# A change to a kernel

A Trainium2 kernel in raw Bass. Each change is traced through the code before it is run; then its result is given, and at the end why.

## The inputs

From the reference program:

~~~python
D_MODEL = 1024
BATCH = 1
SEQ = 256
DEPTH = 1
HEAD_DIM = 64
RWKV_HEADS = 12
RWKV_WIDTH = RWKV_HEADS * HEAD_DIM
DECAY_LORA = 64
ICLR_LORA = 64
GATE_LORA = 128
ATTN_GROUPS = ((128, 1), (512, 4), (2048, 16))
HEADS_PER_GROUP = 4
ATTN_HEADS = HEADS_PER_GROUP * len(ATTN_GROUPS)
ATTN_WIDTH = ATTN_HEADS * HEAD_DIM
ATTN_OUT_WIDTH = HEADS_PER_GROUP * HEAD_DIM
ATTN_BLOCK = 128
ROPE_THETA = 10000.0
D_FF = -(-8 * D_MODEL // (3 * 256)) * 256
SHIFT_WIDTH = 3 * RWKV_WIDTH + DECAY_LORA + ICLR_LORA + GATE_LORA
IN_WIDTH = SHIFT_WIDTH + 3 * ATTN_WIDTH + 2 * D_MODEL
NORM_EPS = 1e-6
GN_EPS = 64e-5
DEPTH_2 = 2
HEAD_DIM_2 = D_MODEL // 16
NSA_HEADS = 8
NSA_KV_GROUPS = 2
FOX_HEADS = 4
MOBA_HEADS = 4
MIX_WIDTH = (NSA_HEADS + FOX_HEADS + MOBA_HEADS) * HEAD_DIM_2
ROPE_DIM = HEAD_DIM_2 // 4
ROPE_THETA_2 = 500000.0
CMP_LEN = 32
CMP_STRIDE = 16
CMP_HIDDEN = 4 * HEAD_DIM_2
SLC_LEN = 64
SLC_TOPN = 8
WIN = 512
MOBA_BLOCK = 256
MOBA_TOPK = 3
QBLOCK = 128
def setup_inputs(seed=0):
    out = dict(first_inputs(seed))
    for name, value in second_inputs(seed + 1).items():
        if name != "x":
            out[name + "_2"] = value
    return out
def setup_inputs(seed=0):
    import zlib
    import numpy as np
    out = dict(_drawn_inputs(seed))
    spreads = {}
    factors = {'g_post_mix': 3.297,
     'w2': 8.0,
     'k_k': 3.583,
     'k_a': 2.856,
     'lnx_w': 4.956,
     'lnx_b': 8.0,
     'g_pre_ffn': 2.757,
     'g_post_ffn': 4.017,
     'norm_g_2': 3.259,
     'b_ada_2': 5.547,
     'fox_fbias_2': 64.0,
     'cmp_pos_2': 6.478}
    for name, (base, spread) in spreads.items():
        noise = np.random.default_rng([zlib.crc32(name.encode()), seed]).standard_normal(out[name].shape)
        drawn = base * np.exp(spread * noise) if base else spread * noise
        out[name] = __import__('jax').numpy.asarray(drawn.astype(out[name].dtype))
    for name, factor in factors.items():
        out[name] = (out[name] * factor).astype(out[name].dtype)
    return out
~~~

## The kernel

This version passes the check below. Parts that the changes do not touch are left out, as marked.

~~~python
import math
from contextlib import ExitStack
import numpy as np
import concourse.bass as bass
from concourse import mybir
F32 = mybir.dt.float32
F32R = mybir.dt.float32r
I32 = mybir.dt.int32
ACT = mybir.ActivationFunctionType
ALU = mybir.AluOpType
AX = mybir.AxisListType
P = 128
D = 1024
S = 256
NT = S // P
KD = D // P
FF = 2816
FC = FF // 256
# ... lines 19 to 27 left out
SLOT = 4096
# ... lines 29 to 44 left out
def columns(widths):
    at, out = 0, {}
    for name, w in widths:
        out[name] = (at, w)
        at += w
    return out, at
# ... lines 51 to 54 left out
IN2_WIDTHS = (512, 512, 512, 512, 512, 284)
# ... lines 56 to 112 left out
def k_tiles(w):
    kdim, n = w.shape
    return np.ascontiguousarray(np.asarray(w).reshape(kdim // P, P, n).transpose(1, 0, 2).reshape(P, -1))
def chunked(w, width=512):
    return np.stack([k_tiles(w[:, j:j + width]) for j in range(0, w.shape[1], width)])
def by_tile(w):
    return np.stack([np.concatenate([k_tiles(w[:, j + n * P:j + (n + 1) * P]) for n in range(4)], 1) for j in range(0, w.shape[1], 512)])
# ... lines 120 to 122 left out
def layout(inp):
# ... lines 124 to 140 left out
    first = np.concatenate([shift, q, k, v[:, :512]], 1)
    in2 = []
    for l in range(LAYERS):
        w = g["w_in_2"][l]
        nq = w[:, :512].reshape(D, 2, 4, HD).transpose(0, 2, 1, 3).reshape(D, 512)
        part = lambda a, b: w[:, a:b]
        chunks = [
            np.concatenate([part(512, 640), part(640, 768), part(768, 896), part(1024, 1152)], 1),
            nq,
            part(1304, 1816),
            part(2076, 2588),
# ... lines 152 to 158 stand in the diff
    down = [g["w_ffn_out"][0]] + [g["ffn_w2_2"][l, f] for l in range(LAYERS) for f in range(2)]
    up = [w.reshape(D, 2, FC, 256).transpose(2, 0, 1, 3).reshape(FC, KD, P, 512).transpose(0, 2, 1, 3).reshape(FC, P, SLOT) for w in up]
    down = [w.reshape(FC, 2, P, D).transpose(0, 2, 1, 3).reshape(FC, P, 2 * D) for w in down]
# ... lines 162 to 183 left out
G_LAYER = G_FFN1 + FC
MIX2_CHUNKS = 7
IN2_ORDER = (0, 4, 5, 1, 2, 3)
PER_LAYER = 2 * FC + MIX2_CHUNKS
class Steps:
    def __init__(self, engine, sem):
        self.engine, self.sem, self.base, self.n = engine, sem, 0, 0
# ... lines 191 to 193 left out
    def settle(self):
        self.engine.wait_ge(self.sem, self.base + self.n)
def wait(engine, sem, value):
    if isinstance(value, int) and value <= 0:
        return
    engine.wait_ge(sem, value)
def build(nc, T, out):
    with ExitStack() as ctx:
# ... lines 202 to 209 left out
        hT = sb("hT", [P, KD, S])
        ring = sb("ring", [P, 2, SLOT])
        ring_down = sb("ring_down", [P, 2, 2 * D])
        with nc.sbuf_tensor("scratch_split", [P, 3072], F32R) as scratch_split:
# ... lines 214 to 218 left out
        with nc.sbuf_tensor("row_split", [P, D], F32R) as row_split:
# ... lines 220 to 233 left out
        mx, nb, rs, ri = (sb(n, [P, 24]) for n in ("mx", "neg_max", "row_sum", "row_scale"))
        c2_row = sb("c2_row", [P, D])
        sums = sb("ada_sums", [P, 2, 4])
        ARENA = 24064
        with nc.sbuf_tensor("split", [P, 18432], F32R) as split:
            pass
        arena = sb("arena", [P, ARENA])
        h_hi, h_lo = (split[:, a:a + 2048].rearrange("p (k n) -> p k n", k=KD) for a in (0, 2048))
# ... lines 242 to 245 left out
        bank = [psum[:, b, :] for b in range(8)]
        early = side = ring_down[:].rearrange("p b n -> p (b n)")
        lora = early[:, 0:2 * RW]
        def K(name, a=0, b=None):
            if name in EARLY_AT:
                at, w = EARLY_AT[name]
                return early[:, at + a:at + (w if b is None else b)]
            at, w = CONST_AT[name]
            return const[:, at + a:at + (w if b is None else b)]
# ... lines 255 to 260 left out
        def places(start, *widths):
            out = []
            for w in widths:
                out.append(arena[:, start:start + w])
                start += w
            assert start <= ARENA, start
            return out
# ... lines 268 to 288 left out
        xn_flat = xn[:].rearrange("p t n -> p (t n)")
        kk = xn_flat[:, 0:1536]
# ... lines 291 to 304 left out
        h1_hi, h1_lo = (split[:, a:a + 2048].rearrange("p (k n) -> p k n", k=KD) for a in (5120, 7168))
        piece = [(scratch_split[:, 0:1024], scratch_split[:, 1024:2048]), (scratch_split[:, 2048:3072], row_split[:]), (split[:, 9216:10240], split[:, 16384:17408])]
        gate_raw = [row[:, j * S:(j + 1) * S] for j in range(4)] + [cos2[:], sin2[:], raw_all[:, 512:512 + S], scratch[:, 2568:2568 + S]]
        ada_slot = arena[:, 19712:23808].rearrange("p (b n) -> p b n", b=4)
# ... lines 309 to 318 stand in the diff
        gh = gh.rearrange("p (h n) -> p h n", h=2)
# ... lines 320 to 326 stand in the diff
        ident = K("ident")
        s_params, s_const, s_x, s_lora, s_layers, s_c = (sem(n + "_loaded") for n in ("params", "const", "x", "lora", "layers", "c"))
        slot_full = [sem("slot0_full"), sem("slot1_full")]
        down_full = [sem("down0_full"), sem("down1_full")]
        ada_used = sem("ada_used")
        w_high, w_low, piece_used = sem("w_high"), sem("w_low"), sem("piece_used")
# ... lines 333 to 346 left out
        cm_full = sem("cm_full")
        cm_evac = sem("cm_evac")
# ... lines 349 to 352 left out
        tm_full = sem("tm_full")
# ... lines 354 to 361 left out
        ht_act = sem("ht_act")
        ht_dve = sem("ht_dve")
        ht_plain = sem("ht_plain")
        row_full = sem("row_full")
        row_ready = sem("row_ready")
# ... lines 367 to 466 left out
        def full_count(g, more=0):
            return 16 * (g // 2 + 1) + 8 * more
# ... lines 469 to 480 left out
        T2, Q2, R2 = tiles(["rope2", "copy", "rope2", "rope2"] + ["rope2"] * 4 + ["copy"] * 4 + ["rope2"] * 4,
# ... lines 482 to 487 stand in the diff
        def since(base, k):
            return base + max(k, 0)
        def behind(base, k):
            return base + k if k > 0 else 0
        UNITS = []
# ... lines 493 to 505 left out
        S_BANK, T_BANK, O_BANK = ((2, 3), (0, 1)), (4, 5), (6, 7)
# ... lines 507 to 509 left out
        def _(sp):
            sp.dma_start(params[:], T["params"]).then_inc(s_params, 16)
            released = [None, None]
            def load(g, src, release):
                if released[0]:
                    wait(sp, *released[0])
                n = src.shape[-1]
                sp.dma_start(ring[:, g % 2, 0:n], src).then_inc(slot_full[g % 2], 16)
                released[:] = [released[1], release]
            def ffn_split(g, f, done=None):
                up, dn = 2 * FC * f, FC * f
                def step(c, i=0):
                    sp.wait_ge(up_low, up + 2 * (c - 1) + 2 * i)
                    sp.dma_start(ring[:, (g + c) % 2], T["up"][FC * f + c + i]).then_inc(slot_full[(g + c) % 2], 16)
# ... lines 524 to 552 left out
            def late_row(r):
                wait(sp, apart_used, r - 3)
                sp.dma_start(late_tile[r % 4], T["ada"][r // 4, :, (r % 4) * D:(r % 4 + 1) * D]).then_inc(apart_full[r % 4], 16)
            for c in range(9):
# ... lines 557 to 560 left out
                if c == 1:
                    sp.dma_start(early[:, 0:EARLY_N], T["early"]).then_inc(s_lora, 16)
                    sp.wait_ge(c_ready, 1)
                    sp.dma_start(c2_row[:], T["c_2"].broadcast_to([P, D])).then_inc(s_c, 16)
# ... lines 565 to 569 left out
            sp.dma_start(c_late, T["c"].broadcast_to([P, D])).then_inc(s_c, 16)
# ... lines 571 to 587 left out
            for l in range(LAYERS):
                g = G_LAYER + PER_LAYER * l
                ffn_split(g, 1 + 2 * l)
# ... lines 591 to 597 stand in the diff
                        sp.dma_start(side, T["cmp1"][2 * l + 1]).then_inc(side_loaded, 16)
                        sp.wait_ge(apart_used, 32 + 4 * ADA_PER_FFN * (2 * l + 2))
# ... lines 600 to 610 left out
            sp.wait_ge(s_out, 16 * NT)
        @block.tensor
        def _(pe):
            mm = pe.matmul
            def chunk(g, more=0):
                pe.wait_ge(slot_full[g % 2], full_count(g, more))
                return up_slot(g)
# ... lines 618 to 623 left out
            def gate_row(n, column, part=range(KD)):
                if part[0] == 0:
                    wait(pe, fin_read, 4 * n)
# ... lines 627 to 708 left out
            def tile(table, base, j, w, dst=None):
                wait(pe, cm_evac, since(base, j - 1))
                n = j % 4
                for k in range(KD):
                    last = mm(bank[4 + j % 2][:, 0:S] if dst is None else dst, w[:, k * 512 + n * P:k * 512 + n * P + P], hT[:, k, :],
                              start=(k == 0), stop=(k == KD - 1))
                last.then_inc(cm_full, 1)
            def rotate(table, base, rbase, j):
                kind, q, r, _ = table[j]
                if r is None:
                    return
                pe.wait_ge(cm_evac, base + j + 1)
                wait(pe, rope_used, since(rbase, r - 1))
                mm(bank[6 + r % 2][:, 0:S], K(kind), raw[:, q % 3, 1:S + 1], start=True, stop=True).then_inc(rope_full, 1)
            def first_projection():
                def split_of(j):
                    pe.wait_ge(w_low, j)
                    return piece[j % 3]
                w = chunk(G_MIX1)
                for j in range(len(T1)):
                    wait(pe, cm_evac, since(0, j - 1))
# ... lines 730 to 733 left out
                    else:
                        hi, lo = split_of(j)
# ... lines 736 to 740 left out
                    last.then_inc(cm_full, 1)
# ... lines 742 to 748 left out
                for p in range(32, 38):
                    width, deep, b, k0 = (512, 2, 0, 2 * (p - 32)) if p < 36 else (256, 4, 2, 4 * (p - 36))
                    hi, lo = split_of(p)
                    if p == 32:
                        pe.wait_ge(kn_clamped, 1)
                    for t in range(NT):
                        rows, dst = slice(t * P, (t + 1) * P), bank[b + t][:, 0:width]
# ... lines 756 to 760 left out
                        if k == KD - 1:
                            last.then_inc(tm_full, 1)
                    if p < 35:
# ... lines 764 to 774 stand in the diff
                for t in range(NT):
                    for h, w in enumerate((w0, side)):
                        for k in range(KD):
                            last = mm(bank[2 * t + h], lhs(k, t), w[:, k * 512:(k + 1) * 512], start=(k == 0), stop=(k == KD - 1))
                        last.then_inc(bank_full, 1)
            def early_gate(j):
                if j % 4 == 0:
                    early_gate.w = chunk(G_GATES + j // 4)
                if j != 1:
                    pe.wait_ge(cm_evac, CM_G + j)
                tile(TG, CM_G, j, early_gate.w, bank[3 if j == 1 else 0][:, 0:S])
            def attention1():
                def heads(i):
                    return [((4 * g + i) // 2, half(i % 2), (4 * g + i) * HD) for g in range(3)]
                def qk(i):
                    wait(pe, s1_max, i)
# ... lines 791 to 801 left out
                for i in range(4):
                    pe.wait_ge(s1_prob, i + 1)
                    wait(pe, s1_tr, 3 * i)
# ... lines 805 to 822 left out
            def rwkv():
# ... lines 824 to 900 left out
                def outputs(ps, lp):
                    scores, vkb = scores_of[ps % 2], vkbs[ps % 2]
                    for kind in range(3):
                        for h in range(2):
                            for e in range(2):
                                for r in range(2):
                                    m, rows = 4 * lp + 2 * h + e, half(r)
# ... lines 908 to 916 left out
                def tail(ps):
# ... lines 918 to 930 left out
                    for kind in range(3):
                        for lp in range(2):
                            for c, z, t in ((0, 0, None), (1, 0, 128), (2, 128, 256)):
                                for e in range(2):
                                    m = 4 * lp + 2 * (c // 2) + e
                                    rows, b = half(c % 2), bank[c % 2][half(e)]
# ... lines 937 to 971 left out
                pe.wait_ge(cm_evac, CM_G + 8)
# ... lines 973 to 991 left out
            def merge():
                w = chunk(G_GATES + 4)
                pe.wait_ge(cm_evac, CM_G + 16)
                for n in range(16):
# ... lines 996 to 999 left out
                    wait(pe, ym_read, n - 1)
# ... lines 1001 to 1007 left out
            def mixer2(l):
                n = 3 + 3 * l
# ... lines 1010 to 1035 stand in the diff
                for j in range(16):
                    for i, src in enumerate((cmp_side, side)):
                        for h in range(2):
                            q = slice(32 * (2 * i + h), 32 * (2 * i + h) + 32)
# ... lines 1040 to 1051 stand in the diff
                        mm(bank[3][half(e), 0:16], NOW("cmp_w2", h * HD, (h + 1) * HD), gh[:, h, e * 16:(e + 1) * 16],
                           start=(h == 0), stop=(h == 1), skip_group_check=True)
                for h in range(2):
                    last = mm(bank[3][:, 64:128], ghrep[:, h], NOW("cmp_w2", (2 + h) * HD, (3 + h) * HD),
                              start=(h == 0), stop=(h == 1), skip_group_check=True)
                last.then_inc(cmp2_full, 1)
                pe.wait_ge(lf_ready, l + 1)
# ... lines 1059 to 1069 stand in the diff
                    for j in range(4):
                        for e in range(2):
# ... lines 1072 to 1079 stand in the diff
                        pe.wait_ge(f_ready, l + 1)
                    if p == 1:
                        pe.wait_ge(cpt_ready, l + 1)
                    if p == 10:
                        pe.wait_ge(cm_out, qbase + Q2)
                    for qs, ks, at in ((slice(0, P), slice(0, P), 0), (slice(P, S), slice(0, S), P)):
                        width = ks.stop - ks.start
# ... lines 1087 to 1098 left out
                def turn(p):
                    for e in range(2):
                        u = 2 * p + e
# ... lines 1102 to 1108 stand in the diff
                    first = p == 0 or UNITS[2 * p - 2][0] != pair
                    final = LAST_OF_PAIR[pair] == p
                    dst = bank[O_BANK[pair % 2]]
                    if first:
                        wait(pe, o_ready, behind(8 * l, pair - 1))
# ... lines 1114 to 1119 left out
                    for a, b, t in ((0, S, 0), (P, S, 1)):
                        for e in range(2):
                            u, vc = (2 * p + e) % 4, UNITS[2 * p + e][4]
                            src = pt[:, u, 0:S] if t == 0 else pt[:, u, S:S + P]
# ... lines 1124 to 1139 stand in the diff
                    if i == 2:
                        rotate(T2, base, rbase, 15)
                        pe.wait_ge(cm_evac, base + 16)
                    if i == 3:
                        pe.wait_ge(rope_used, rbase + R2)
# ... lines 1145 to 1159 left out
            pe.wait_ge(row_ready, 1)
# ... lines 1161 to 1172 left out
        def _(act):
# ... lines 1174 to 1249 left out
            def channel_major(table, base, qbase, part=range(64)):
                for j, (kind, q, _, dest) in enumerate(table):
                    if j not in part:
                        continue
                    act.wait_ge(cm_full, base + j + 1)
                    if q is not None:
                        wait(act, cm_out, since(qbase, q - 2))
                        dest = raw[:, q % 3, 1:S + 1]
                    f(dest, bank[4 + j % 2][:, 0:S], ACT.Sigmoid if kind == "sigmoid" else ACT.Copy).then_inc(cm_evac, 1)
                    if table is T1 and j == KK_ROOT:
                        act.wait_ge(kn_clamped, 1)
                        f(norm_kk, norm_kk, ACT.Sqrt).then_inc(kn_sqrt, 1)
                    if table is T1:
                        high_piece(j + 3)
# ... lines 1264 to 1299 left out
            def rwkv():
# ... lines 1301 to 1337 left out
                for ps in range(PAIRS // 2):
                    beside = ps < PAIRS // 2 - 1
                    for j in range(len(LEVELS)):
                        for lp in range(2):
                            q = (ps * len(LEVELS) + j) * 2 + lp
                            act.wait_ge(w_full, q + 1)
                            wait(act, p_full, q - 1)
                            f(inv_w[:, 4 * lp:4 * lp + 4].rearrange("p m n -> p (m n)"), bank[lp][:, 0:S], ACT.Copy).then_inc(w_ready, 1)
# ... lines 1346 to 1351 left out
                    for lp in range(2):
                        act.wait_ge(nw_full, 2 * ps + lp + 1)
                        f(nw[:, 4 * lp:4 * lp + 4].rearrange("p m n -> p (m n)"), bank[lp], ACT.Copy, scale=-1.0).then_inc(nw_ready, 1)
# ... lines 1355 to 1357 left out
                    for step, z in ((0, 0), (1, 128)):
                        act.wait_ge(m_full, 2 * ps + step + 1)
                        f(state[:, :, step + 1], bank[1 - step][:, z:z + 128].rearrange("p (w n) -> p w n", w=2), ACT.Copy).then_inc(m_ready, 1)
                    act.wait_ge(yc_full, ps + 1)
                    f(ymix[:, ps * 512:(ps + 1) * 512].rearrange("p (w r n) -> p r w n", r=2, n=C),
                      psum[:, 2:4, 0:S].rearrange("p r (w n) -> p r w n", n=C), ACT.Copy).then_inc(pass_done, 1)
                for j in range(8):
                    f(sig[:, j * S:(j + 1) * S], gate_raw[j], ACT.Sigmoid)
                channel_major(TG, CM_G, 0, (8,))
                act.wait_ge(gn_dve, 2)
# ... lines 1368 to 1378 stand in the diff
                f(ftmp[:, 16:24], ftmp[:, 8:16], ACT.Exp).then_inc(fx_exp, 1)
                act.wait_ge(fx_exp, l + 1)
# ... lines 1381 to 1387 stand in the diff
                    act.wait_ge(s_max, U + i + 1)
# ... lines 1389 to 1398 stand in the diff
                f(cpt, bank[0][:, 0:S], ACT.Copy).then_inc(cpt_ready, 1)
                channel_major(T2, base, qbase, (14,))
                exps(1)
                channel_major(T2, base, qbase, (15,))
                for i in range(2, NP + 4):
                    if i < NP:
                        exps(i)
                    if 2 <= i < NP + 2:
                        p = i - 2
                        act.wait_ge(t_full, 2 * (U + p) + 2)
                        wait(act, pv_full, behind(U, p - 1))
                        f(pt[:, (2 * p + 1) % 4], bank[T_BANK[1]][:, 0:384], ACT.Copy).then_inc(t_ready[1], 1)
                    for pair, p in LAST_OF_PAIR.items():
                        if p + 4 == i:
                            act.wait_ge(pv_full, U + p + 1)
                            f(o2[:, pair * S:(pair + 1) * S], bank[O_BANK[pair % 2]][:, 0:S], ACT.Copy).then_inc(o_ready, 1)
# ... lines 1415 to 1419 left out
            act.wait_ge(ht_act, 1)
            act.wait_ge(ht_dve, 1)
            f(h1_hi, hT[:], ACT.Copy).then_inc(w_high, 1)
# ... lines 1423 to 1426 left out
            for i in range(4):
                act.wait_ge(tm_full, i + 1)
                a, b = ((0, 512), (512, 768))[i // 2]
                f(v1[:, i % 2, a:b], bank[i][:, 0:b - a], ACT.Copy).then_inc(tm_ready, 1)
# ... lines 1431 to 1434 left out
            act.wait_ge(cm_evac, CM_G + 9)
# ... lines 1436 to 1460 left out
        def _(dve):
# ... lines 1462 to 1620 left out
            def low_piece(j):
                c, n = (j // 4, j % 4) if j < 36 else (9, j - 36)
                hi, lo = piece[j % 3]
                dve.wait_ge(w_high, j)
                tt(lo, ring[:, (G_MIX1 + c) % 2, n * D:(n + 1) * D], hi.bitcast(F32), ALU.subtract).then_inc(w_low, 1)
            def kk_norms(j):
# ... lines 1627 to 1634 left out
                if j in KK_INVERTED:
                    dve.wait_ge(kn_sqrt, 1)
                    part = norm_kk[:, KK_INVERTED.index(j) * 512:KK_INVERTED.index(j) * 512 + 512]
                    dve.reciprocal(part, part).then_inc(kn_rec, 1)
            def channel_major(table, base, qbase, rbase, part=range(64)):
                for j, (kind, q, r, dest) in enumerate(table):
                    if j not in part:
                        continue
                    if table is T1:
                        low_piece(j + 3)
                    if kind == "shift":
                        dve.wait_ge(cm_pre, q + 1)
                        stt(dest, pre[:, q % 3], PR("mu", j, j + 1), raw[:, q % 3, 1:S + 1], ALU.mult, ALU.add).then_inc(cm_out, 1)
                    elif r is not None:
                        sin = K("sin1") if kind == "rope1" else sin2[:]
                        if kind == "rope2":
                            dve.wait_ge(trig_ready, 1)
                        dve.wait_ge(rope_full, rbase + r + 1)
                        tt(rot[:, r % 2], bank[6 + r % 2][:, 0:S], sin, ALU.mult).then_inc(rope_used, 1)
                        dve.wait_ge(rope_used, rbase + r + 1)
                        dve.wait_ge(cm_pre, qbase + q + 1)
                        tt(dest, rot[:, r % 2], pre[:, q % 3], ALU.add).then_inc(cm_out, 1)
                    if table is T1:
                        if j % 2:
                            ada_beside(j // 2)
                        kk_norms(j)
            def masked_max(dst, scores, mask, out):
                return dve.tensor_tensor_reduce(out=dst, in0=scores, in1=mask, scale=1.0, scalar=-3e38, op0=ALU.add, op1=ALU.max, accum_out=out)
# ... lines 1663 to 1687 left out
            def rwkv():
# ... lines 1689 to 1738 left out
                for ps in range(PAIRS // 2):
# ... lines 1740 to 1778 left out
                    for lp in range(2):
                        gt = krs[ps % 2][lp][:, :, 1].rearrange("p h (r n) -> p r h n", r=2)
# ... lines 1781 to 1798 left out
            def merge():
                dve.wait_ge(cm_evac, CM_G + 16)
                for n in range(16):
# ... lines 1802 to 1804 left out
                    else:
                        j = n - 8
                        wait(dve, ym_ready, j - 1)
# ... lines 1808 to 1817 left out
            def mod_rest(l):
# ... lines 1819 to 1821 left out
                v(stt(mod_scale[:, 1:3], mod3[:, 1:3, 1], 1.0, NOW("norm_g", KD, 3 * KD).rearrange("p (s k) -> p s k", s=2), ALU.add, ALU.mult))
                v(ts(mod_gate[:, 2], mod3[:, 2, 2], 0.5, None, ALU.mult))
                dve.tensor_copy(mod_gate[:, 1], mod3[:, 1, 2]).then_inc(mod_ready, 1)
# ... lines 1825 to 1831 stand in the diff
                for i in range(2):
                    for par in range(2):
                        h = half(par)
                        for g in range(2):
                            z = cm2[h, i * S:(i + 1) * S] if g == par else bank[i][h, 0:S]
                            pos = NOW("cmp_pos", 16 * i, 16 * i + 16)[h]
                            for jh in range(2):
                                zz = z.rearrange("p (r j q) -> p j r q", j=8, q=2)[:, :, jh:jh + 15, par]
                                last = tt(zb[h, i, 8 * jh:8 * jh + 8, g, 0:15], zz, pos[:, 8 * jh:8 * jh + 8].unsqueeze(2).broadcast_to([HD, 8, 15]), ALU.add)
# ... lines 1841 to 1846 stand in the diff
                v.settle()
# ... lines 1848 to 1853 stand in the diff
                v.settle()
                v(dve.reciprocal(g2sig, g2sig))
# ... lines 1856 to 1865 left out
                for h in range(2):
                    last = dve.tensor_copy(ghrep[:, h].rearrange("p (g r c) -> p g r c", g=2, r=4),
                                           bank[3][:, P + 64 + 32 * h:P + 96 + 32 * h].rearrange("p (g c) -> p g c", g=2).unsqueeze(2).broadcast_to([P, 2, 4, 16]))
# ... lines 1869 to 1874 stand in the diff
                tt(vblk, bank[3][:, 64:128].unsqueeze(1).broadcast_to([P, 8, HD]), K("cmp_block").unsqueeze(2).broadcast_to([P, 8, HD]),
                   ALU.mult).then_inc(cmp_ready, 1)
# ... lines 1877 to 1883 stand in the diff
                    v(tt(csm4[:, :, 4 * e:4 * e + 4], bank[e][:, 0:128].rearrange("p (t h c) -> p t h c", t=2, h=4),
                         K("cmp_add").rearrange("p (t c) -> p t c", t=2).unsqueeze(2).broadcast_to([P, 2, 4, 16]), ALU.add))
# ... lines 1886 to 1889 left out
                tt(csm3, csm3, cst[:, 0:16].unsqueeze(2).broadcast_to([P, 16, 16]), ALU.subtract).then_inc(cs_sub, 1)
# ... lines 1891 to 1901 left out
                tt(csm3, csm3, cst[:, 48:64].unsqueeze(2).broadcast_to([P, 16, 16]), ALU.mult).then_inc(cs_prob, 1)
                def maxima(i):
                    dve.wait_ge(s_full, U + i + 1)
                    wait(dve, t_full, 2 * behind(U, i - 2))
                    dve.memset(mx[:, 16:17], 0.0)
# ... lines 1907 to 1914 stand in the diff
                    c = 4 * (i % 3)
# ... lines 1916 to 1919 left out
                    else:
                        v(dve.reciprocal(ri[:, 12 + c:16 + c], rs[:, c:c + 4]))
# ... lines 1922 to 1927 stand in the diff
                channel_major(T2, base, qbase, rbase, (13,))
                maxima(1)
                channel_major(T2, base, qbase, rbase, (14, 15))
                for i in range(2, NP + 2):
# ... lines 1932 to 1937 left out
                    wait(dve, pv_full, behind(U, p - 1))
                    dve.tensor_copy(pt[:, (2 * p) % 4], bank[T_BANK[0]][:, 0:384]).then_inc(t_ready[0], 1)
# ... lines 1940 to 1949 left out
            stt(mod_scale[:, 0], mod3[:, 0, 1], 1.0, PR("g_norm", 0, KD), ALU.add, ALU.mult).then_inc(mod_ready, 1)
            dve.wait_ge(mod_ready, 1)
            modulate(0, 0, False)
            dve.wait_ge(w_high, 1)
            tt(h1_lo, hT[:], h1_hi.bitcast(F32), ALU.subtract).then_inc(w_low, 1)
# ... lines 1955 to 1999 left out
        def _(pool):
            g = Steps(pool, pool_step)
            tt, ts = pool.tensor_tensor, pool.tensor_scalar
            def channel_major(table, base, qbase, part=range(64)):
                for j, (kind, q, _, _) in enumerate(table):
                    if q is None or j not in part:
                        continue
                    pool.wait_ge(cm_evac, base + j + 1)
                    wait(pool, cm_out, since(qbase, q - 2))
                    if kind == "shift":
                        tt(pre[:, q % 3], raw[:, q % 3, 0:S], raw[:, q % 3, 1:S + 1], ALU.subtract).then_inc(cm_pre, 1)
                    else:
                        if kind == "rope2":
                            pool.wait_ge(trig_ready, 1)
                        cos = K("cos1") if kind == "rope1" else cos2[:]
                        tt(pre[:, q % 3], raw[:, q % 3, 1:S + 1], cos, ALU.mult).then_inc(cm_pre, 1)
                    if table is T1 and j == KK_SQUARED:
                        pool.wait_ge(kk0_ready, 1)
                        tt(norm_kk, kk, kk, ALU.mult).then_inc(sq_ready, 1)
                    if table is T1 and j == KK_DONE:
                        pool.wait_ge(kn_rec, 3)
                        tt(kk, kk, norm_kk, ALU.mult).then_inc(kk_ready, 1)
# ... lines 2022 to 2032 left out
            def rwkv():
# ... lines 2034 to 2064 left out
                def first(ps):
# ... lines 2066 to 2113 left out
            for l in range(LAYERS):
                add(2 + 3 * l)
                channel_major(T2, CM_2 + 16 * l, Q1 + Q2 * l, range(14))
                for p in range(NP):
                    if p == 1:
                        channel_major(T2, CM_2 + 16 * l, Q1 + Q2 * l, range(14, 16))
                    pool.wait_ge(r_scale, NP * l + p + 1)
# ... lines 2121 to 2127 stand in the diff
                add(4 + 3 * l)
# ... lines 2129 to 2140 left out
~~~

## The check

Each version is built for the chip and then run in the instruction-level simulator with its race detector on. The run must end, and the outputs must be finite and agree with the reference within bounds. A version can fail by a data race, a semaphore race, a deadlock, NaN or inf, wrong values, a read of memory that it has not written, or a refusal by the build. The simulator fills memory that was never written with NaN and refuses most reads of bytes that still belong to an earlier tile.

## Change 1, to the kernel above

~~~diff
--- before.py
+++ after.py
@@ -152,7 +152,7 @@
             np.concatenate([part(896, 1024), part(1152, 1280), part(1816, 2072)], 1),
             np.concatenate([part(2588, 2844), part(1280, 1304), part(2072, 2076)], 1),
         ]
-        in2.append(np.concatenate([k_tiles(c) for c in chunks], 1))
+        in2.append(np.concatenate([by_tile(c)[0] if i in (1, 2, 3) else k_tiles(c) for i, c in enumerate(chunks)], 1))
     w_out2 = g["w_out_2"].copy()
     w_out2[:, :512] = g["w_out_2"][:, :512].reshape(LAYERS, 2, 4, HD, D).transpose(0, 2, 1, 3, 4).reshape(LAYERS, 512, D)
     up = [g["w_ffn_in"][0]] + [g["ffn_w13_2"][l, f] for l in range(LAYERS) for f in range(2)]
@@ -309,10 +309,13 @@
         posf, ang, turns, pos_i, late0, late1, c_late = places(19968, S, S, S, S, D, D, D)
         late_tile = [late0, late1, xn[:, 0], xn[:, 1]]
         pos_i = pos_i.bitcast(I32)
-        (cm2, v2, gh, ghrep, kcmp, vblk, csm, cpt, f_pos, f_neg, g2sig, ftmp, cst, gt) = places(
-            0, 4096, 1592, 64, 256, 16, 512, 256, 256, 256, 256, 48, 48, 64, P)
-        o2 = arena[:, 12288:14336]
-        pb, pt = places(14336, 6 * 384, 4 * 384)
+        cm2, v2, pb_last = places(12288, 4096, 1592, 384)
+        gt, = places(23808, P)
+        vblk, csm, cpt, f_pos, f_neg, ghrep, gh, kcmp, g2sig, ftmp, cst = (
+            xn_flat[:, a:a + w] for a, w in columns(tuple(enumerate((512, 256, 256, 256, 256, 256, 64, 16, 48, 48, 64))))[0].values())
+        o2, pt = places(6144, 2048, 4 * 384)
+        pb = [arena[:, 10240 + b * 384:10240 + (b + 1) * 384] for b in range(5)] + [pb_last]
+        piece2 = [(split[:, a:a + 1024], split[:, a + 1024:a + 2048]) for a in (4096, 6144, 8192)]
         zb, lf8 = places(18432, 1024, 256)
         v2 = v2.rearrange("p (t n) -> p t n", t=NT)
         zb = zb.rearrange("p (i j g c) -> p i j g c", i=2, j=16, g=2)
@@ -320,7 +323,6 @@
         ghrep = ghrep.rearrange("p (h n) -> p h n", h=2)
         vblk = vblk.rearrange("p (h n) -> p h n", h=8)
         lf8 = lf8.rearrange("p (t n) -> p t n", t=2)
-        pb = pb.rearrange("p (b n) -> p b n", b=6)
         pt = pt.rearrange("p (b n) -> p b n", b=4)
         g2sig = g2sig.rearrange("p (t n) -> p t n", t=2)
         cmp_side = arena[:, 19712:23808]
@@ -482,6 +484,9 @@
                            [cm2[:, j * S:(j + 1) * S] for j in range(16)])
         KK_SCALED, KK_SQUARED, KK_SUMMED, KK_CLAMPED, KK_ROOT, KK_INVERTED, KK_DONE = 13, 14, 17, 19, 20, (23, 25, 27), 29
         CM_G, CM_2 = len(T1), len(T1) + len(TG)
+        PIECES2 = 20
+        def low_at(l, p):
+            return 37 + (PIECES2 + 1) * l + 2 + p
         DONE_MIX1, DONE_FFN1, DONE_A, DONE_MIX2, DONE_B, PER_LAYER_DONE = 0, 4, 7, 10, 14, 10
         def split_index(n):
             return n - 1 - (n - 1) // 3
@@ -591,7 +596,7 @@
                 g += FC
                 for c, part in enumerate(IN2_ORDER):
                     a, w = IN2_AT[part], 8 * IN2_WIDTHS[part]
-                    used = (cm_full, 48 + 16 * l + 4 * (part + 1)) if part < 4 else (tm_full, 4 + 4 * l + 2 * (part - 3))
+                    used = (w_low, low_at(l, 4 * c - 1)) if c else (cm_full, 48 + 16 * l + 4)
                     load(g + c, T["in2"][l, :, a:a + w], used)
                     if c == 1:
                         sp.wait_ge(down_done, FC * (2 + 2 * l))
@@ -764,11 +769,6 @@
                         last.then_inc(piece_used, 1)
                     if p == 32:
                         rotate(T1, 0, 0, len(T1) - 1)
-            def token_half(w, width, b, t):
-                for k in range(KD):
-                    last = mm(bank[b][:, 0:width], hT[:, k, t * P:(t + 1) * P], w[:, k * width:(k + 1) * width],
-                              start=(k == 0), stop=(k == KD - 1))
-                last.then_inc(tm_full, 1)
             def project(g, lhs, sides):
                 w0 = chunk(g)
                 pe.wait_ge(side_loaded, 16 * sides)
@@ -1010,26 +1010,53 @@
                 g = G_LAYER + PER_LAYER * l + FC
                 base, qbase, rbase, U = CM_2 + 16 * l, Q1 + Q2 * l, R1 + R2 * l, NP * l
                 wait_ht(n)
-                def tiles_of(part, w, *js):
+                def split_of(p):
+                    pe.wait_ge(w_low, low_at(l, p))
+                    return piece2[p % 3]
+                def tiles_of(*js):
                     for j in js:
-                        tile(T2, base, j, w)
+                        wait(pe, cm_evac, since(base, j - 1))
+                        hi, lo = split_of(j + 4)
+                        dst = bank[4 + j % 2][:, 0:S]
+                        for k in range(KD):
+                            c = slice(k * P, (k + 1) * P)
+                            mm(dst, hi[:, c], h_hi[:, k], start=(k == 0), stop=False, skip_group_check=True)
+                            mm(dst, hi[:, c], h_lo[:, k], start=False, stop=False, skip_group_check=True)
+                            last = mm(dst, lo[:, c], h_hi[:, k], start=False, stop=(k == KD - 1), skip_group_check=True)
+                        last.then_inc(cm_full, 1)
                         if j % 4:
                             rotate(T2, base, rbase, j - 1)
-                w = chunk(g + IN2_ORDER.index(0))
-                tiles_of(0, w, 0, 1, 2, 3)
-                w = chunk(g + IN2_ORDER.index(4))
-                token_half(w, 512, 4, 0)
-                rotate(T2, base, rbase, 3)
-                token_half(w, 512, 5, 1)
-                pe.wait_ge(row_ready, n + 1)
+                def token_piece(p, width, b):
+                    hi, lo = split_of(p)
+                    for t in range(NT):
+                        rows, dst = slice(t * P, (t + 1) * P), bank[b + t][:, 0:width]
+                        for kk in range(2):
+                            k, c = 2 * (p % 4) + kk, slice(kk * width, (kk + 1) * width)
+                            mm(dst, h_hi[:, k, rows], hi[:, c], start=(k == 0), stop=False, skip_group_check=True)
+                            mm(dst, h_lo[:, k, rows], hi[:, c], start=False, stop=False, skip_group_check=True)
+                            last = mm(dst, h_hi[:, k, rows], lo[:, c], start=False, stop=(k == KD - 1), skip_group_check=True)
+                        if p % 4 == 3:
+                            last.then_inc(tm_full, 1)
+                    if p % 4 < 3:
+                        last.then_inc(piece_used, 1)
+                w = chunk(g)
+                for j in range(4):
+                    tile(T2, base, j, w)
+                    if j:
+                        rotate(T2, base, rbase, j - 1)
                 pe.wait_ge(cm_out, qbase + 1)
                 for i in range(2):
                     last = mm(bank[i][:, 0:S], K("swap"), cm2[:, i * S:(i + 1) * S], start=True, stop=True)
                 last.then_inc(swap_full, 1)
-                w = chunk(g + IN2_ORDER.index(5))
+                pe.wait_ge(cm_evac, base + 4)
+                for p in range(4):
+                    token_piece(p, 512, 4)
+                    if p == 0:
+                        rotate(T2, base, rbase, 3)
                 pe.wait_ge(rope_used, rbase + 3)
-                for t in range(NT):
-                    token_half(w, IN2_WIDTHS[5], 6 + t, t)
+                for p in range(4, 8):
+                    token_piece(p, IN2_WIDTHS[5], 6)
+                pe.wait_ge(row_ready, n + 1)
                 pe.wait_ge(side_loaded, 16 * (2 * l + 2))
                 pe.wait_ge(cmp_loaded, 16 * (l + 1))
                 pe.wait_ge(zb_ready, l + 1)
@@ -1040,12 +1067,11 @@
                             last = mm(bank[2][q, 0:P], zb[:, i, j].rearrange("p g c -> p (g c)"), src[:, j * S + h * P:j * S + h * P + P],
                                       start=(j == 0), stop=(j == 15), skip_group_check=True)
                 last.then_inc(cmp_full, 1)
-                w = chunk(g + IN2_ORDER.index(1))
                 pe.wait_ge(tm_ready, 4 + 4 * l + 4)
-                tiles_of(1, w, 4)
+                tiles_of(4)
                 pe.wait_ge(gelu_ready, l + 1)
                 pe.transpose(bank[3][:, P:2 * P], gt, ident).then_inc(cmp2_full, 1)
-                tiles_of(1, w, 5)
+                tiles_of(5)
                 pe.wait_ge(ghrep_ready, l + 1)
                 for e in range(2):
                     for h in range(2):
@@ -1059,11 +1085,10 @@
                 mm(bank[2][:, 0:P], lf8[:, 0], K("tri"), start=True, stop=True)
                 mm(bank[2][:, P:S], lf8[:, 0], K("ones"), start=True, stop=False, skip_group_check=True)
                 mm(bank[2][:, P:S], lf8[:, 1], K("tri"), start=False, stop=True, skip_group_check=True).then_inc(f_full, 1)
-                tiles_of(1, w, 6, 7)
-                w = chunk(g + IN2_ORDER.index(2))
-                tiles_of(2, w, 8)
+                tiles_of(6, 7)
+                tiles_of(8)
                 rotate(T2, base, rbase, 7)
-                tiles_of(2, w, 9)
+                tiles_of(9)
                 pe.wait_ge(cmp_ready, l + 1)
                 pe.wait_ge(cm_out, qbase + 7)
                 for t in range(NT):
@@ -1072,8 +1097,7 @@
                             last = mm(bank[e][:, t * 64 + j * 16:t * 64 + (j + 1) * 16], cm2[half(e), (4 + j) * S + t * P:(4 + j) * S + (t + 1) * P],
                                       kcmp[half(e), 0:16], start=True, stop=True)
                 last.then_inc(cs_full, 1)
-                tiles_of(2, w, 10, 11)
-                w = chunk(g + IN2_ORDER.index(3))
+                tiles_of(10, 11)
                 def qk(p):
                     wait(pe, s_max, behind(U, p - 1))
                     if p == 0:
@@ -1102,7 +1126,7 @@
                         pe.wait_ge(p_ready, 2 * U + u + 1)
                         wait(pe, t_ready[e], behind(U, p))
                         for n in range(3):
-                            last = pe.transpose(bank[T_BANK[e]][:, n * P:(n + 1) * P], pb[:, u % 6, n * P:(n + 1) * P], ident)
+                            last = pe.transpose(bank[T_BANK[e]][:, n * P:(n + 1) * P], pb[u % 6][:, n * P:(n + 1) * P], ident)
                         last.then_inc(t_full, 1)
                 def pv(p):
                     pair, _, _, _, _, gate, _ = UNITS[2 * p]
@@ -1124,16 +1148,16 @@
                             last = mm(dst[half(e), a:b], v2[:, t, vc:vc + HD], src, start=(first and gate is None and t == 0), stop=(final and t == 1),
                                       skip_group_check=True)
                     last.then_inc(pv_full, 1)
-                tiles_of(3, w, 12)
+                tiles_of(12)
                 qk(0)
-                tiles_of(3, w, 13)
+                tiles_of(13)
                 pe.wait_ge(cs_prob, l + 1)
                 for t in range(NT):
                     last = pe.transpose(bank[0][:, t * P:(t + 1) * P], csm[:, t * P:(t + 1) * P], ident)
                 last.then_inc(cst_full, 1)
-                tiles_of(3, w, 14)
+                tiles_of(14)
                 qk(1)
-                tiles_of(3, w, 15)
+                tiles_of(15)
                 for i in range(2, NP + 3):
                     if i < NP:
                         qk(i)
@@ -1368,11 +1392,38 @@
                 f(sq, sq, ACT.Sqrt).then_inc(gn_sd, 1)
             def mixer2(l):
                 base, qbase, U = CM_2 + 16 * l, Q1 + Q2 * l, NP * l
-                channel_major(T2, base, qbase, range(0, 4))
-                for i, (c0, c1) in enumerate(((0, 512), (512, 796))):
+                n, g = 3 + 3 * l, G_LAYER + PER_LAYER * l + FC
+                def high_piece2(p):
+                    c, width = 1 + p // 4, 2 * IN2_WIDTHS[5] if 4 <= p < 8 else D
+                    if p % 4 == 0:
+                        act.wait_ge(slot_full[(g + c) % 2], full_count(g + c))
+                    used = p - 3
+                    if used >= 8:
+                        act.wait_ge(cm_full, base + used - 4 + 1)
+                    elif used >= 0 and used % 4 == 3:
+                        act.wait_ge(tm_full, 4 + 4 * l + 2 * (used // 4 + 1))
+                    elif used >= 0:
+                        act.wait_ge(piece_used, 3 + 6 * l + 3 * (used // 4) + used % 4 + 1)
+                    f(piece2[p % 3][0][:, 0:width], ring[:, (g + c) % 2, (p % 4) * width:(p % 4 + 1) * width], ACT.Copy).then_inc(w_high, 1)
+                def token_out(i):
+                    c0, c1 = ((0, 512), (512, 796))[i]
                     for t in range(NT):
                         act.wait_ge(tm_full, 4 + 4 * l + 2 * i + t + 1)
                         f(v2[:, t, c0:c1], bank[4 + 2 * i + t][:, 0:c1 - c0], ACT.Copy).then_inc(tm_ready, 1)
+                channel_major(T2, base, qbase, (0,))
+                act.wait_ge(ht_act, n + 1)
+                act.wait_ge(ht_dve, n + 1)
+                f(h_hi, hT[:], ACT.Copy).then_inc(w_high, 1)
+                for j in range(1, 4):
+                    channel_major(T2, base, qbase, (j,))
+                    high_piece2(j - 1)
+                for p in range(3, 7):
+                    high_piece2(p)
+                token_out(0)
+                for p in range(7, 10):
+                    high_piece2(p)
+                token_out(1)
+                high_piece2(10)
                 act.wait_ge(tm_ready, 8 + 4 * l)
                 f(g2sig, v2[:, :, 768:792], ACT.Exp, scale=-1.0).then_inc(gate_exp, 1)
                 act.wait_ge(fx_neg, l + 1)
@@ -1381,7 +1432,9 @@
                 f(ftmp[:, 24:32], ftmp[:, 16:24], ACT.Ln, bias=1.0).then_inc(fx_ln, 1)
                 act.wait_ge(cmp_full, l + 1)
                 f(gt, bank[2][:, 0:P], ACT.Gelu_apprx_tanh).then_inc(gelu_ready, 1)
-                channel_major(T2, base, qbase, range(4, 11))
+                for j in range(4, 11):
+                    channel_major(T2, base, qbase, (j,))
+                    high_piece2(j + 7)
                 act.wait_ge(cs_sub, l + 1)
                 f(csm, csm, ACT.Exp, scale=SCALE).then_inc(cs_exp, 1)
                 def exps(i):
@@ -1389,10 +1442,12 @@
                     c = 4 * (i % 3)
                     for e in range(2):
                         for q, (a, b) in enumerate(((0, P), (P, 384))):
-                            part = pb[:, (2 * i + e) % 6, a:b]
+                            part = pb[(2 * i + e) % 6][:, a:b]
                             last = f(part, part, ACT.Exp, bias=nb[:, c + 2 * e + q:c + 2 * e + q + 1], scale=SCALE, accum_out=rs[:, c + 2 * e + q:c + 2 * e + q + 1])
                     last.then_inc(p_raw, 1)
-                channel_major(T2, base, qbase, range(11, 13))
+                for j in range(11, 13):
+                    channel_major(T2, base, qbase, (j,))
+                    high_piece2(j + 7)
                 exps(0)
                 channel_major(T2, base, qbase, (13,))
                 act.wait_ge(cst_full, l + 1)
@@ -1825,7 +1880,19 @@
                 dve.wait_ge(mod_ready, 4 + 2 * l)
             def mixer2(l):
                 base, qbase, rbase, U = CM_2 + 16 * l, Q1 + Q2 * l, R1 + R2 * l, NP * l
-                channel_major(T2, base, qbase, rbase, range(0, 4))
+                g = G_LAYER + PER_LAYER * l + FC
+                def low_piece2(*ps):
+                    for p in ps:
+                        c, width = 1 + p // 4, 2 * IN2_WIDTHS[5] if 4 <= p < 8 else D
+                        hi, lo = (a[:, 0:width] for a in piece2[p % 3])
+                        dve.wait_ge(w_high, low_at(l, p))
+                        tt(lo, ring[:, (g + c) % 2, (p % 4) * width:(p % 4 + 1) * width], hi.bitcast(F32), ALU.subtract).then_inc(w_low, 1)
+                dve.wait_ge(w_high, low_at(l, -1))
+                tt(h_lo, hT[:], h_hi.bitcast(F32), ALU.subtract).then_inc(w_low, 1)
+                channel_major(T2, base, qbase, rbase, (0,))
+                low_piece2(0, 1)
+                channel_major(T2, base, qbase, rbase, (2,))
+                low_piece2(2, 3)
                 dve.wait_ge(swap_full, l + 1)
                 dve.wait_ge(cm_evac, base + 2)
                 dve.wait_ge(pool_zero, 3)
@@ -1841,6 +1908,9 @@
                                 if not (i == 1 and par == 1 and g == 1 and jh == 1):
                                     v(last)
                 last.then_inc(zb_ready, 1)
+                low_piece2(4, 5)
+                channel_major(T2, base, qbase, rbase, (3,))
+                low_piece2(6, 7, 8, 9)
                 dve.wait_ge(tm_ready, 8 + 4 * l)
                 xf = ftmp[:, 0:8].rearrange("p (t n) -> p t n", t=2)
                 v(tt(xf, v2[:, :, 792:796], NOW("fox_bias").unsqueeze(1).broadcast_to([P, 2, 4]), ALU.add))
@@ -1848,6 +1918,7 @@
                 v(ts(ftmp[:, 32:40], ftmp[:, 0:8], -1.0, None, ALU.mult))
                 v.settle()
                 tt(ftmp[:, 8:16], ftmp[:, 0:8], ftmp[:, 32:40], ALU.min).then_inc(fx_neg, 1)
+                low_piece2(10)
                 v(ts(ftmp[:, 40:48], ftmp[:, 0:8], 0.0, 1 / SCALE, ALU.min, ALU.mult))
                 dve.wait_ge(gate_exp, l + 1)
                 v(ts(g2sig, g2sig, 1.0, None, ALU.add))
@@ -1869,6 +1940,7 @@
                     if h == 0:
                         v(last)
                 last.then_inc(ghrep_ready, 1)
+                low_piece2(11)
                 channel_major(T2, base, qbase, rbase, (4,))
                 dve.wait_ge(cmp2_full, 2 * l + 2)
                 v(dve.tensor_copy(kcmp, bank[3][:, 0:16]))
@@ -1877,7 +1949,10 @@
                 dve.wait_ge(f_full, l + 1)
                 v(dve.tensor_copy(f_pos, bank[2][:, 0:S]))
                 ts(f_neg, bank[2][:, 0:S], -1.0, None, ALU.mult).then_inc(f_ready, 1)
-                channel_major(T2, base, qbase, rbase, range(5, 8))
+                for j in range(5, 8):
+                    low_piece2(j + 7)
+                    channel_major(T2, base, qbase, rbase, (j,))
+                low_piece2(15, 16)
                 dve.wait_ge(cs_full, l + 1)
                 csm4 = csm.rearrange("p (t h c) -> p t h c", t=2, h=8)
                 for e in range(2):
@@ -1907,8 +1982,8 @@
                     c = 4 * (i % 3)
                     for e in range(2):
                         b = bank[S_BANK[i % 2][e]]
-                        v(masked_max(pb[:, (2 * i + e) % 6, 0:P], b[:, 0:P], K("causal", P, S), mx[:, c + 2 * e:c + 2 * e + 1]))
-                        v(masked_max(pb[:, (2 * i + e) % 6, P:384], b[:, P:384], K("causal"), mx[:, c + 2 * e + 1:c + 2 * e + 2]))
+                        v(masked_max(pb[(2 * i + e) % 6][:, 0:P], b[:, 0:P], K("causal", P, S), mx[:, c + 2 * e:c + 2 * e + 1]))
+                        v(masked_max(pb[(2 * i + e) % 6][:, P:384], b[:, P:384], K("causal"), mx[:, c + 2 * e + 1:c + 2 * e + 2]))
                     v.settle()
                     ts(nb[:, c:c + 4], mx[:, c:c + 4], -SCALE, None, ALU.mult).then_inc(s_max, 1)
                 def scales(i):
@@ -1922,6 +1997,7 @@
                         v.settle()
                         tt(ri[:, c:c + 4].rearrange("p (e t) -> p e t", e=2), ri[:, 12 + c:16 + c].rearrange("p (e t) -> p e t", e=2),
                            g2sig[:, :, gate:gate + 13:12].rearrange("p t e -> p e t"), ALU.mult).then_inc(r_scale, 1)
+                low_piece2(17, 18, 19)
                 maxima(0)
                 channel_major(T2, base, qbase, rbase, (12,))
                 scales(0)
@@ -2121,7 +2197,7 @@
                     c = 4 * (p % 3)
                     for e in range(2):
                         for q, (a, b) in enumerate(((0, P), (P, 384))):
-                            part, s = pb[:, (2 * p + e) % 6, a:b], c + 2 * e + q
+                            part, s = pb[(2 * p + e) % 6][:, a:b], c + 2 * e + q
                             last = tt(part, part, ri[:, s:s + 1].broadcast_to([P, b - a]), ALU.mult)
                         last.then_inc(p_ready, 1)
                 add(3 + 3 * l)
~~~

### Trace

1. The diff, hunk by hunk.
- Layout: in2 chunks 1, 2, 3 become tile-major through `by_tile(c)[0]`.
- Buffers: cm2, v2 and pb_last move to arena 12288 and up, gt to 23808. Eleven small tensors move into `xn_flat`. o2 goes to 6144, pt to 8192, pb to 10240. `piece2` is three hi/lo pairs in `split` at 4096, 6144 and 8192.
- Counts: `PIECES2 = 20` and `low_at`.
- SP: release of in2 chunks c > 0 is now on w_low.
- PE: `token_half` is dropped. Tiles 4 to 15 and both token groups use hi/lo pieces, banks 4/5 and 6/7. The row_ready wait moves after the swap.
- ACT: `high_piece2`, `token_out` and h_hi are added; pb is indexed as a list.
- DVE: a new `g`, `low_piece2`, h_lo and calls spread over mixer2; pb as a list.
- Pool: pb as a list.

2. Shapes. `by_tile(c)[0]` concatenates four `k_tiles` of [P, 1024], so tile n sits at n*1024 and k at k*128, matching `hi[:, c]` with `c = slice(k*P, ...)`. Chunk 4 pieces are 1024 wide (two k of 512). Chunk 5 pieces are 568 wide (two k of 284). `IN2_ORDER` puts part 4 at c=1, part 5 at c=2, parts 1, 2, 3 at c=3, 4, 5. With p = j+4, tile 4 is piece 8, c = 1+8//4 = 3. The layout agrees.

3. Space and aliasing. The small tensors sum to 512+1280+64+16+48+48+64 = 2032, within 2048 of xn_flat. cm2 12288-16384, v2 to 17976, pb_last to 18360, below zb at 18432. gt 23808-23936 clears cmp_side. `split` was released before `arena` was placed, and the code treats the two as the same memory, so pt (8192-9728) and o2 (6144-8192) would share bytes with pieces 1 and 2. The ACT write of pt waits for t_full, which PE raises after tile 15; the tensor engine page says matmuls complete in order, so the last pieces are consumed. Whether the following FFN fills 6144-8192 before o2 has been read is in lines left out.

4. Counts of w_low. `low_piece(j)` waits `w_high >= j` and `split_of(j)` waits `w_low >= j`; with h1 as increment 1, pieces begin at 2 and end at 37, total 37. `low_at(0, -1)` = 38 is h_lo, `low_at(0, 0)` = 39 is piece 0, and layer 1 starts 21 later. piece_used was 3 (p = 32, 33, 34). For piece 7, used=4 gives 3+3+0+1 = 7: pieces 0, 1, 2 and 4. For piece 6, used=3 waits tm_full 4+2 = 6, both token tiles. These agree.

5. Deadlock? ACT's high 3 waits for token piece 0. PE gets there after swap (`cm_out qbase+1`, DVE's tile 0) and `cm_evac base+4`, already issued by ACT before high 2. DVE gives low 0 and 1 before tile 2's rotation. PE's `rope_used rbase+3` waits for DVE tile 3, placed after low 4 and 5, which need only pieces 1 and 2 consumed. A middle trip: high 12 waits `cm_full base+6` (tile 5), whose low 9 precedes DVE's tm_ready wait. The last: high 19 waits `cm_full base+13`, tile 12, needing low 16, issued before cs_full. No cycle appears.

6. The moved row_ready wait. Could swap into banks 0 and 1 overtake a read of the gate row? The PSUM page lets only ScalarE and VectorE read PSUM. The printed mixer2 streams begin after any such read, and `cm_out qbase+1` follows ACT's tile 0 evacuation and DVE's tile 0 work. With the FIFO order that page gives for both engines, it seems covered, though the row reader itself is left out.

7. Ring slots on the DVE. `low_piece2` reads `ring[:, (g + c) % 2, ...]`, where `g` is the local of DVE's `mixer2`, set by `g = G_LAYER + PER_LAYER * l + FC`. Does anything rebind it? The zb loop in the same function body has `for g in range(2):`, directly inside `for par in range(2)`, with no inner function. `low_piece2` is a closure, so it sees the current value of that variable. Pieces 0 to 3 are emitted before the loop with the right `g`. Calls from `low_piece2(4, 5)` on see `g = 1`.

8. Does parity hide that? `PER_LAYER = 2 * FC + MIX2_CHUNKS` = 22+7 = 29 with FC = 11, an odd number. The true g therefore has opposite parities at l=0 and l=1, and exactly one of the two layers (LAYERS is DEPTH_2 = 2) has an even g. In that layer every low piece from 4 to 19 reads the other slot. ACT's `mixer2` unpacks `n, g` and has no such loop, and SP uses its own `g`, so hi and the loads remain right.

9. The consequence in that layer. Piece 4 has c=2 and belongs in slot g%2; DVE reads slot (g+1)%2, where chunk 1 lay. SP's load of g+3 into that slot waits only for `(w_low, low_at(l, 3))`, chunk 1's release, which DVE gives with low 3, before low 4. That DMA may therefore write the slot while DVE reads it for pieces 4 to 7. DVE's waits up to there are w_high for its piece, whose slot_full wait covers g+2, and none names the completion of g+3. Nothing orders the DMA write with the read.
Later pieces are similar: 8 to 11 read the slot of g+2/g+4, whose load is freed by `low_at(l, 7)`. The values would also be wrong, since lo becomes other weights minus hi.

10. Weighing. Counts, layout and queue order close. The rebinding of `g` is certain in one layer. The first thing met is an unordered DMA write of ring against DVE reads of it, which the race detector should report before the outputs are compared; wrong values stand behind it. The forecast is a data race.

Verdict before the run: it fails with a data race (chance of passing: 3 in 100).

### Result

The version failed with a data race.

~~~text
RaceCondition: Single-core race (core 0)
READ(ring) without proper synchronization with prior op WRITE(ring) that updates slot1_full to 352, but this READ only waited on slot1_full >= 336. The prior op is SDMA packets on HWDGE queue of SP (qSPDynamicHW) engines 0,1,2,3,4,5,6,7,8,9,10,11,12,13,14,15 (#187 on engine 0).
Prior Instruction I-440 :  SP DMACopy wait:S[w_low]>=42 out=[dt.float32@ring_set+4096:[[8192, 128], [1, 4096]]] in=[dt.float32@in_in2_set+4096:[[22752, 128], [1, 4096]]] queue=qSPDynamicHW mode=Copy oob_is_err=True cce_op=AluOpType.bypass single_packet=False ant_dge_precooked=True  update:S[slot1_full]+=16
Current Instruction I-11836 : DVE TensorTensor wait:S[w_high]>=43 out=[dt.float32r@split_set+7168:[[18432, 128], [1, 568]]] in=[dt.float32@ring_set+4096:[[8192, 128], [1, 568]], dt.float32@split_set+6144:[[18432, 128], [1, 568]]] op=AluOpType.subtract  update:S[w_low]++1
~~~

## Trying a fix

Step 7 found this. `w_high>=43` is `low_at(0, 4)`, so I-11836 is low piece 4. It reads slot 1 under `slot1_full >= 336`, while I-440, released at `w_low>=42`, raises it to 352. The slot base needs a name that `for g in range(2)` cannot rebind.

~~~diff
--- before.py
+++ after.py
@@ -1881,5 +1881,5 @@
             def mixer2(l):
                 base, qbase, rbase, U = CM_2 + 16 * l, Q1 + Q2 * l, R1 + R2 * l, NP * l
-                g = G_LAYER + PER_LAYER * l + FC
+                g_in2 = G_LAYER + PER_LAYER * l + FC
                 def low_piece2(*ps):
                     for p in ps:
@@ -1887,5 +1887,5 @@
                         hi, lo = (a[:, 0:width] for a in piece2[p % 3])
                         dve.wait_ge(w_high, low_at(l, p))
-                        tt(lo, ring[:, (g + c) % 2, (p % 4) * width:(p % 4 + 1) * width], hi.bitcast(F32), ALU.subtract).then_inc(w_low, 1)
+                        tt(lo, ring[:, (g_in2 + c) % 2, (p % 4) * width:(p % 4 + 1) * width], hi.bitcast(F32), ALU.subtract).then_inc(w_low, 1)
                 dve.wait_ge(w_high, low_at(l, -1))
                 tt(h_lo, hT[:], h_hi.bitcast(F32), ALU.subtract).then_inc(w_low, 1)
~~~

Every low piece now reads the slot that ACT used for its high piece, after the `slot_full` wait that `w_high` carries, and SP reloads it only after the chunk's last `w_low`. No count or space total changes. The printed orders of pieces 4 to 19 close. The remaining risk is a second fault hidden so far: reuse of `split`, `xn_flat` or the ring by left-out lines around the FFN. A pass is more likely than not. Chance of passing: 75 in 100.

The patched version passed the check.

The pass confirms the cause of the try and shows no second fault; the patched version was not run on a chip. The patch cures the fault: it changes only which slot the low pieces read and adds no wait. It gives up nothing of the change. Renaming the variable of `for g in range(2):` in the zb loop would also have done.

## Why change 1 failed

The rule is Python's: a closure looks up a name of its enclosing function when it is called, not when it is defined. Before the change no printed line of DVE's `mixer2` read `ring`, and the zb loop's `g` served only the loop; `low_piece` of the first mixer takes its slot from `G_MIX1`. A chip would be harmed: nothing orders the DMA write with the DVE read, and lo would be built from another chunk's weights.

The trace in hindsight. Step 7 decided it, by finding `for g in range(2):` in the body that `low_piece2` closes over. Steps 8 and 9 carried it to the unordered load of chunk g+3. Step 8 left open which layer has the even `g`; the message places it at l = 0.

The counts of step 4 recompute: 38, 39, 21 per layer, 7 and 6.

Steps 3 and 6 rested partly on left-out lines, the FFN's use of 6144 to 8192 and the gate row's reader. The patched version keeps the layout, the moved `row_ready` wait and the queue order, so its pass closes those doubts, and step 5's question of a cycle, for the simulator. The wrong lo values that steps 9 and 10 named are gone from it too.

To carry over. When a change adds a helper that closes over a variable, look for any later loop or assignment in the enclosing function that rebinds that name. Then recompute the slot for the calls after it in each layer, since parity can make one layer right by chance.
